# A change to a kernel

A Trainium2 kernel in raw Bass. Each change is traced through the code before it is run; then its result is given, and at the end why.

## The inputs

From the reference program:

~~~python
D_MODEL = 1024
BATCH = 1
SEQ = 256
DEPTH = 2
GRID_W = 64
CTX_LEN = 256
CONV_W = 256
CONV_K = 31
RET_HEADS = 6
RET_DK = 32
RET_DV = 64
RET_W = RET_HEADS * RET_DV
RET_CHUNK = 128
RET_GN_EPS = 1e-5
MLA_HEADS = 6
MLA_Q_RANK = 192
MLA_KV_RANK = 128
MLA_D_NOPE = 64
MLA_D_ROPE = 32
MLA_D_V = 64
MLA_W = MLA_HEADS * MLA_D_V
MLA_SCALE = (MLA_D_NOPE + MLA_D_ROPE) ** -0.5
Q_BLOCK = 128
MIX_W = CONV_W + RET_W + MLA_W
ROPE_DIM = 32
ROPE_PAIRS = ROPE_DIM // 4
ROPE_BASE = 10000.0
N_EXPERTS = 16
N_GROUPS = 4
EXPERTS_PER_GROUP = N_EXPERTS // N_GROUPS
TOP_K = 2
D_EXPERT = 256
EPS = 1e-6
IN_SIZES = (2 * CONV_W, RET_HEADS * RET_DK, RET_HEADS * RET_DK, RET_W, RET_W, RET_W,
            MLA_Q_RANK, MLA_KV_RANK, MLA_D_ROPE)
IN_COLS = 2 * CONV_W + 2 * RET_HEADS * RET_DK + 3 * RET_W + MLA_Q_RANK + MLA_KV_RANK + MLA_D_ROPE
kernel_name = "hymba_conv_retnet_mla_groupmoe_dit"
_drawn_inputs = setup_inputs
def setup_inputs(seed: int = 0) -> dict:
    key = jax.random.key(seed)
    ks = jax.random.split(key, 24)
    f32 = jnp.float32
    def nrm(k, shape, scale):
        return jax.random.normal(k, shape, f32) * scale
    D = D_MODEL
    return {
        "x": nrm(ks[0], (BATCH, SEQ, D), 1.0),
        "c": nrm(ks[1], (BATCH, D), 1.0),
        "ctx": nrm(ks[2], (BATCH, CTX_LEN, D), 1.0),
        "c_ctx": nrm(ks[3], (D,), 1.0),
        "ada_w": nrm(ks[4], (DEPTH, D, 6 * D), 0.5 * D ** -0.5),
        "ada_b": nrm(ks[5], (DEPTH, 6 * D), 0.02),
        "norm1_w": 1.0 + nrm(ks[6], (DEPTH, D), 0.05),
        "norm2_w": 1.0 + nrm(ks[7], (DEPTH, D), 0.05),
        "w_in": nrm(ks[8], (DEPTH, D, IN_COLS), D ** -0.5),
        "conv_dw": nrm(ks[9], (DEPTH, CONV_K, CONV_W), CONV_K ** -0.5),
        "conv_b": nrm(ks[10], (DEPTH, CONV_W), 0.02),
        "conv_ln_w": 1.0 + nrm(ks[11], (DEPTH, CONV_W), 0.05),
        "conv_ln_b": nrm(ks[12], (DEPTH, CONV_W), 0.02),
        "mla_q_norm_w": 1.0 + nrm(ks[13], (DEPTH, MLA_Q_RANK), 0.05),
        "mla_w_uq": nrm(ks[14], (DEPTH, MLA_Q_RANK, MLA_HEADS * (MLA_D_NOPE + MLA_D_ROPE)), MLA_Q_RANK ** -0.5),
        "mla_kv_norm_w": 1.0 + nrm(ks[15], (DEPTH, MLA_KV_RANK), 0.05),
        "mla_w_ukv": nrm(ks[16], (DEPTH, MLA_KV_RANK, MLA_HEADS * (MLA_D_NOPE + MLA_D_V)), MLA_KV_RANK ** -0.5),
        "w_out": nrm(ks[17], (DEPTH, MIX_W, D), MIX_W ** -0.5),
        "router_w": nrm(ks[18], (D, N_EXPERTS), D ** -0.5),
        "router_bias": nrm(ks[19], (N_EXPERTS,), 0.01),
        "moe_w_gate": nrm(ks[20], (DEPTH, N_EXPERTS, D, D_EXPERT), D ** -0.5),
        "moe_w_up": nrm(ks[21], (DEPTH, N_EXPERTS, D, D_EXPERT), D ** -0.5),
        "moe_w_down": nrm(ks[22], (DEPTH, N_EXPERTS, D_EXPERT, D), D_EXPERT ** -0.5),
        "final_norm_w": 1.0 + nrm(ks[23], (D,), 0.05),
    }
def setup_inputs(seed=0):
    import zlib
    import numpy as np
    out = dict(_drawn_inputs(seed))
    spreads = {}
    factors = {'conv_b': 8.0,
     'conv_ln_w': 2.747,
     'conv_ln_b': 5.76,
     'mla_q_norm_w': 8.0,
     'mla_kv_norm_w': 8.0}
    for name, (base, spread) in spreads.items():
        noise = np.random.default_rng([zlib.crc32(name.encode()), seed]).standard_normal(out[name].shape)
        drawn = base * np.exp(spread * noise) if base else spread * noise
        out[name] = __import__('jax').numpy.asarray(drawn.astype(out[name].dtype))
    for name, factor in factors.items():
        out[name] = (out[name] * factor).astype(out[name].dtype)
    return out
~~~

## The kernel

This version passes the check below. Parts that the changes do not touch are left out, as marked.

~~~python
from contextlib import ExitStack
import concourse.bass as bass
from concourse import mybir
P = 128
D = 1024
DEPTH = 2
SEQ = 256
NT = 4
KD = D // P
CONV_W, CONV_K = 256, 31
HEADS, RET_DK, RET_DV = 6, 32, 64
CHUNK_PAD = SEQ + CONV_K - 1
Q_RANK, KV_RANK, D_NOPE, D_ROPE, D_V = 192, 128, 64, 32, 64
D_QK = D_NOPE + D_ROPE
# ... lines 15 to 18 left out
QKW, VW = 2 * HEADS * RET_DK, HEADS * RET_DV
# ... lines 20 to 28 left out
AX_X = mybir.AxisListType.X
NQ = [4, 2]
CONV_U, QK_U, V_U, LAT_U, GF_U, GB_U = range(6)
UNIT_COLS = [(0, 512), (512, QKW), (896, VW), (2048, LATW), (1280, VW), (1664, VW)]
# ... lines 33 to 63 left out
def build(nc, dram, out):
# ... lines 65 to 68 left out
    ada_per_layer = 12
# ... lines 70 to 73 left out
    def before(l, per):
        return sum(per[:l])
    with ExitStack() as ctx:
# ... lines 77 to 80 left out
        ps = ctx.enter_context(nc.psum_tensor("ps", [P, 8, 512], F32))
# ... lines 82 to 92 left out
        stage = sb("stage", [P, 1536])
        tmp = sb("tmp", [P, 768])
        w_uq = sb("w_uq", [P, 2, HEADS * D_QK])
        w_ukv = sb("w_ukv", [P, HEADS * P])
        cqT = sb("cqT", [P, 2, 512])
        ckvT = sb("ckvT", [P, 512])
        sel = sb("sel", [P, 2, P])
        ident = sb("ident", [P, P])
# ... lines 101 to 104 left out
        c_pad = sb("c_pad", [P, KD, 32])
# ... lines 106 to 115 left out
        gn_rstd = sb("gn_rstd", [P, 2, 12])
        neg_max = sb("neg_max", [P, 2])
        prob_sum = sb("prob_sum", [P, NT, HEADS])
# ... lines 119 to 124 left out
        ada_bias = sb("ada_bias", [P, 2, 512])
# ... lines 126 to 128 left out
        retT = hT_buf[:, 0:HEADS * SEQ].rearrange("p (h n) -> p h n", h=HEADS)
# ... lines 130 to 142 left out
        qT = work1[0:D_QK, 0:HEADS * 512].rearrange("p (h n) -> p h n", h=HEADS)
        KT = mod[0:D_QK, 0:2, :, :].rearrange("p a b n -> p (a b n)")[:, 0:HEADS * 512].rearrange(
            "p (h n) -> p h n", h=HEADS)
# ... lines 146 to 151 left out
        probsT = work2[:, 1024:2048].rearrange("p (b n) -> p b n", b=2)
        y_moe = work2[:, 0:2048].rearrange("p (c n) -> p c n", c=2)
# ... lines 154 to 159 stand in the diff
        he_buf = work1[:, 512:1024].rearrange("p (b n) -> p b n", b=2)
        heT_buf = work1[:, 2 * D:2 * D + 512].rearrange("p (b n) -> p b n", b=2)
# ... lines 162 to 168 left out
        def mod_rows(l, a, u):
            if a == 0:
                held = (v_mla, o_mla)[u // 3][:, :, :].rearrange("p t n -> p (t n)")
                return held[:, u % 3 * 512:u % 3 * 512 + 512]
            if u >= 4:
                return gate_rows[:, u - 4, :]
            c0 = u * 512 if u < 3 else 2 * NT * VW
            return tokens[:, c0:c0 + 512]
# ... lines 177 to 189 left out
        s_ada_rows = sem("s_ada_rows")
# ... lines 191 to 218 left out
        s_cstd = sem("s_cstd")
# ... lines 220 to 222 left out
        s_mask = [sem("s_mask_f"), sem("s_mask_b")]
        s_ret_pv = [sem("s_ret_pv_f"), sem("s_ret_pv_b")]
        s_retT = sem("s_retT")
        s_retT_ps = sem("s_retT_ps")
        s_gn_y = sem("s_gn_y")
        s_gn_cent = sem("s_gn_cent")
        s_gn_sq = sem("s_gn_sq")
        s_gn_var = sem("s_gn_var")
        s_gn_rstd = sem("s_gn_rstd")
        s_gn_norm = sem("s_gn_norm")
        s_ret_out = sem("s_ret_out")
# ... lines 234 to 279 left out
        s_dve = sem("s_dve")
        s_pool = sem("s_pool")
# ... lines 282 to 288 stand in the diff
        def norm_base(l, a):
            return sum(NORM_TILES[:l]) + (0, 4, 4 + NQ[l])[a] if l < DEPTH else sum(NORM_TILES)
# ... lines 291 to 293 left out
        MLA_JOBS = [[("k", h) for h in range(HEADS)] + [("v", t) for t in range(NT)] +
                    [("q", t, half) for t in range(NQ[l]) for half in range(2)] for l in range(DEPTH)]
        per_mla = [len(j) for j in MLA_JOBS]
        ATTN = [[(t, h) for t in range(NQ[l]) for h in range(HEADS)] for l in range(DEPTH)]
        per_attn = [len(j) for j in ATTN]
        RET_PASSES = [NQ[l] // 2 for l in range(DEPTH)]
        per_ret = [HEADS * r for r in RET_PASSES]
# ... lines 301 to 305 left out
        def ended(gg, items, k, back):
            place = list(items).index(k) - back
# ... lines 308 to 323 left out
        def _(sp):
            def load_unit(n):
# ... lines 326 to 334 left out
                if u[0] == "ada":
# ... lines 336 to 340 left out
                    if b >= 2:
                        sp.wait_ge(s_ada_rows, b - 1)
# ... lines 343 to 346 left out
                elif u[0] == "in":
                    c0, w = UNIT_COLS[u[2]]
# ... lines 349 to 454 left out
        def tok(t):
            return slice(t * P, (t + 1) * P)
        def key_tile(s, slot):
            return 2 + slot if slot < 2 else 2 * s + slot - 2
        def in_group(n):
            return tmp[:, 700:700 + 4 * n].rearrange("p (t g) -> p t g", t=n)
# ... lines 461 to 464 left out
        def _(pe):
            T = nc.tensor
            def modulate(l, a, u):
                n = ada_at(l, a, u)
                w_wait(pe, unit_at[("ada", l, a, u)])
                w = unit_view(unit_at[("ada", l, a, u)])
                if n >= 2:
                    pe.wait_ge(s_ada_rows, n - 1)
# ... lines 473 to 479 stand in the diff
            def broadcast(l, a, u):
                pe.wait_ge(s_ada_rows, ada_at(l, a, u) + 1)
                for s in range(2):
                    if (l, a, u, s) in mod_at:
# ... lines 484 to 486 left out
                        T.matmul(ps[:, 2 + b % 2, :], sel[:, s, :], mod_rows(l, a, u),
                                 start=True, stop=True).then_inc(s_ada_bc, 1)
            def transpose_h(l, a, tiles):
                for t in tiles:
# ... lines 491 to 493 left out
                    for b in range(2):
                        if i >= 1:
                            pe.wait_ge(s_hT, 2 * (i - 1) + b + 1)
                        for j in range(4):
                            last = T.transpose(ps[:, 6 + b, j * P:(j + 1) * P], h[:, 4 * b + j, :], ident[:, :])
                        last.then_inc(s_hT_ps, 1)
            def project_conv(l):
# ... lines 501 to 504 left out
                pe.wait_ge(s_ada_rows, l * ada_per_layer + (6 if l else 4))
                pe.wait_ge(s_mod, mod_at[(l, 0, 4, 0)])
                width = NQ[l] * P
                for m in (2, 3, 0, 1):
                    for k in range(KD):
                        last = T.matmul(ps[:, m, 0:width], w[:, k, tok(m)], hT[:, k, 0:width],
                                        start=(k == 0), stop=(k == KD - 1))
                    last.then_inc(s_conv_ps, 1)
            def project(l, us):
                for i, (u, t) in enumerate(PROJ_JOBS[l]):
# ... lines 515 to 523 left out
                    for k in range(KD):
                        last = T.matmul(ps[:, 4 + j % 2, 0:UNIT_COLS[u][1]], hT[:, k, tok(t)], w[:, k, :],
# ... lines 526 to 550 left out
            def retention(l, s):
                r0 = before(l, per_ret) + s * HEADS
                def scores(h0):
                    pair = (h0, h0 + 1)
                    for h in pair:
# ... lines 556 to 558 left out
                        elif s == 1 and h < 2:
                            pe.wait_ge((s_ccent, s_cstd)[h], (2 * (l + 1), l + 1)[h])
                        else:
                            pe.wait_ge(s_mask[0], r - 1)
                            pe.wait_ge(s_mask[1], r - 1)
                    slots = range(4) if s == 0 else (2, 3)
                    for slot in slots:
                        for h in pair:
                            q0, side = 32 * (h % 4), h // 4
                            bank = 2 * (h % 2) + slot // 2 if s == 0 else h % 2
                            last = T.matmul(ps[:, bank, slot % 2 * SEQ:(slot % 2 + 1) * SEQ],
                                            qkT[q0:q0 + 32, 2 + side, tok(key_tile(s, slot))],
                                            qkT[q0:q0 + 32, side, s * SEQ:(s + 1) * SEQ], start=True, stop=True,
# ... lines 572 to 574 left out
                def sums(h):
                    r = r0 + h
                    steps = [(j, j) for j in range(2) if s == 0] + [(2, 3), (3, 2)]
                    for n, js in enumerate(steps):
                        for f, j in enumerate(js):
                            if n == 0:
                                pe.wait_ge(s_mask[f], r + 1)
                            cols = slice(0, SEQ) if n < len(steps) - 1 else tok(1 - f)
                            at = h % 2 * SEQ
                            last = T.matmul(ps[RET_DV * f:RET_DV * (f + 1), 4 + h // 2, at + cols.start:at + cols.stop],
                                            v_ret[:, key_tile(s, j), h * RET_DV:(h + 1) * RET_DV], masked[r % 2][:, f, j, cols],
                                            start=(n == 0), stop=(n == len(steps) - 1), tile_position=(0, RET_DV * f))
                            if n == len(steps) - 1:
                                last.then_inc(s_ret_pv[f], 1)
                if s == 0:
                    pe.wait_ge(s_ada_rows, l * ada_per_layer + 8)
# ... lines 591 to 595 left out
                else:
                    pe.wait_ge(s_gn_y, 4 * (before(l, RET_PASSES) + s))
                for h in range(0, HEADS, 2):
                    if h + 2 < HEADS:
# ... lines 600 to 602 left out
            def turn_retention(l, s):
                g = before(l, RET_PASSES) + s
# ... lines 605 to 612 stand in the diff
                    pe.wait_ge(s_mask[f], before(l, per_ret) + HEADS)
                pe.wait_ge(s_taps, 2 * CONV_K * (l + 1))
                for c in range(2):
                    last = T.matmul(ps[:, 0, 0:NQ[l] * P], ones_mean[:, :], acc[:, c, 0:NQ[l] * P],
                                    start=(c == 0), stop=(c == 1))
                last.then_inc(s_cmean_ps, 1)
            def conv_var(l):
                pe.wait_ge(s_csq, 2 * (l + 1))
                for c in range(2):
                    last = T.matmul(ps[:, 1, 0:NQ[l] * P], ones_mean[:, :], conv_sq[:, c, 0:NQ[l] * P],
                                    start=(c == 0), stop=(c == 1))
                last.then_inc(s_cvar_ps, 1)
            def mla_job(l, i):
                job = MLA_JOBS[l][i]
                j = before(l, per_mla) + i
                bank = 2 + j % 2
                if i >= 2:
                    pe.wait_ge(s_mla_sb, j - 1)
                if job[0] == "k":
                    h = job[1]
                    last = T.matmul(ps[0:D_NOPE, bank, :], w_ukv[:, h * P:h * P + D_NOPE], ckvT[:, :],
                                    start=True, stop=True)
                elif job[0] == "v":
                    vs = w_ukv[:, :].rearrange("p (h n) -> p h n", h=HEADS)[:, :, D_NOPE:]
                    last = T.matmul(ps[:, bank, 0:HEADS * D_V], ckvT[:, tok(job[1])], vs, start=True, stop=True)
                else:
                    _, t, half = job
                    for k in range(2):
                        last = T.matmul(ps[:, bank, 0:288], cqT[0:96, k, tok(t)],
                                        w_uq[0:96, k, half * 288:(half + 1) * 288], start=(k == 0), stop=(k == 1))
                last.then_inc(s_mla_ps, 1)
            def transpose_q(l, t):
                i = before(l, NQ) + t
                if t < 2:
                    pe.wait_ge(s_q_rope, 2 * l + t + 1)
# ... lines 648 to 658 stand in the diff
                items = ATTN[l]
                n0 = before(l, per_attn)
                pe.wait_ge(s_kr, l + 1)
                pe.wait_ge(s_mla_sb, before(l + 1, per_mla))
                pe.wait_ge(s_cstd, l + 1)
# ... lines 664 to 670 stand in the diff
                        pe.wait_ge(s_exp, n0 + i - 1)
                    keys = slice(0, 512) if t < 2 else slice(SEQ, 512)
                    T.matmul(ps[:, (n0 + i) % 2, 0:keys.stop - keys.start], qT[:, h, tok(t)], KT[:, h, keys],
                             start=True, stop=True).then_inc(s_score_ps, 1)
                def turn(i):
# ... lines 676 to 680 left out
                    for j in range(4 if t < 2 else 2):
                        last = T.transpose(ps[:, 2 + n % 2, tok(j)], probs[:, n % 2, tok(j)], ident[:, :])
                    last.then_inc(s_pT_ps, 1)
                def values(i):
                    t, h = items[i]
# ... lines 686 to 691 stand in the diff
                    last.then_inc(s_pv, 1)
                scores(0)
                for i in range(len(items)):
                    if i + 1 < len(items):
                        scores(i + 1)
# ... lines 697 to 702 stand in the diff
                pe.wait_ge(s_mod, mod_at[(l, 1, 4, 0)])
                for t in range(NQ[l]):
                    for b in range(2):
                        if b == 0:
                            pe.wait_ge(s_ret_out, i0 + t + 1)
# ... lines 708 to 712 left out
                        for j in range(3):
                            last = T.transpose(ps[:, 2 + b, tok(j)], o[:, tok(j)], ident[:, :])
# ... lines 715 to 717 left out
                for t in range(NQ[l]):
                    pe.wait_ge(s_oT, 2 * (i0 + t + 1))
                    for c in range(2):
# ... lines 721 to 726 left out
                        for k in range(KD):
                            lhs = convT[:, k, tok(t)] if k < 2 else oT[:, k - 2, tok(t)]
                            last = T.matmul(ps[:, 4 + c, :], lhs, w[:, k, :], start=(k == 0), stop=(k == KD - 1))
                        last.then_inc(s_out_ps, 1)
                        if l + 1 < DEPTH and 1 <= i <= 6:
                            modulate(l + 1, 0, i - 1)
# ... lines 733 to 739 left out
            def logits(l, t):
                pe.wait_ge(s_hT, 2 * (norm_base(l, 1) + t + 1))
                for k in range(KD):
                    last = T.matmul(ps[:, 2, t * N_EXPERTS:(t + 1) * N_EXPERTS], h2T[:, t % 2, k, :], router_w[:, k, :],
# ... lines 744 to 893 left out
            for u in range(4):
                modulate(0, 0, u)
# ... lines 896 to 899 left out
            for l in range(DEPTH):
# ... lines 901 to 908 left out
                if l == 0:
                    modulate(l, 0, 4)
                    modulate(l, 0, 5)
# ... lines 912 to 914 left out
                for u in (4, 5):
                    modulate(l, 1, u)
# ... lines 917 to 924 left out
                    mla_job(l, i)
                conv_var(l)
# ... lines 927 to 944 stand in the diff
                    broadcast(l, 1, u)
# ... lines 946 to 955 left out
        def _(act):
            S = nc.scalar
# ... lines 958 to 968 left out
            for dst, src in (
                (x[:, 0:2, :], dram["x"][0].rearrange("(t p) n -> p t n", p=P)),
                (x[:, 2:4, :], dram["ctx"][0].rearrange("(t p) n -> p t n", p=P)),
                (ident[:, :], dram["const_ident"]),
            ):
                act.dma_start(dst, src).then_inc(s_x, 16)
            def square_sums(l, a, tiles):
                for t in tiles:
# ... lines 977 to 979 left out
                    elif l:
# ... lines 981 to 983 left out
                    S.activation(square_junk, x[:, t, :], ACT.Square, accum_out=rstd[:, t:t + 1]).then_inc(s_sumsq, 1)
            def copy_hT(l, a, tiles):
                for t in tiles:
                    i = norm_base(l, a) + t
                    for b in range(2):
# ... lines 989 to 991 left out
                        dst = h2T[:, t % 2, 4 * b:4 * b + 4, :] if a else hT[:, 4 * b:4 * b + 4, tok(t)]
                        S.activation(dst, ps[:, 6 + b, :].rearrange("p (k n) -> p k n", k=4),
                                     ACT.Copy).then_inc(s_hT, 1)
            def project(l, us):
                dst = {QK_U: qk_tok, V_U: v_ret, LAT_U: lat_tok}
                for i, (u, t) in enumerate(PROJ_JOBS[l]):
# ... lines 998 to 1004 left out
                    if u in dst:
                        S.activation(dst[u][:, t, :], got, ACT.Copy).then_inc(s_proj, 1)
                    else:
                        S.activation(gate_act[:, u - GF_U, t, :], got, ACT.Silu).then_inc(s_proj, 1)
                    if u == LAT_U:
# ... lines 1010 to 1012 left out
                        if t < NQ[l]:
                            chain(S.activation(junk, lat_tok[:, t, 0:Q_RANK], ACT.Square,
                                               accum_out=lat_sumsq[:, t, 0:1]))
                        S.activation(junk[:, 0:KV_RANK], lat_tok[:, t, Q_RANK:Q_RANK + KV_RANK], ACT.Square,
                                     accum_out=lat_sumsq[:, t, 1:2]).then_inc(s_lat_sq, 1)
            def copy_qkT(l):
                for t in range(NT):
# ... lines 1020 to 1022 left out
                    S.activation(qkT[:, f0::2, tok(t)], got[:, f0::2, :], ACT.Copy).then_inc(s_qkT, 1)
                    S.activation(qkT[0:64, f0 + 1::2, tok(t)], got[0:64, f0 + 1::2, :], ACT.Copy).then_inc(s_qkT, 1)
            def copy_latT(l):
                act.wait_ge(s_small, 16 * N_SMALL * (l + 1))
                for t in range(NT):
                    act.wait_ge(s_latT_ps, NT * l + t + 1)
                    bank = 6 + t % 2
                    if t < NQ[l]:
                        for k in range(2):
                            S.activation(cqT[0:96, k, tok(t)], ps[0:96, bank, k * P:(k + 1) * P], ACT.Copy,
                                         scale=q_norm[0:96, k:k + 1]).then_inc(s_latT, 1)
                    S.activation(ckvT[:, tok(t)], ps[:, bank, 2 * P:3 * P], ACT.Copy,
                                 scale=kv_norm[:, 0:1]).then_inc(s_latT, 1)
                    S.activation(KT[D_NOPE:D_QK, 0, tok(t)], ps[0:D_ROPE, bank, 3 * P:4 * P], ACT.Copy).then_inc(s_latT, 1)
# ... lines 1037 to 1049 stand in the diff
                    for f in range(2):
                        act.wait_ge(s_ret_pv[f], before(l, per_ret) + HEADS * s + 2 * (b + 1))
                    S.activation(retT[:, 2 * b:2 * b + 2, :], ps[:, 4 + b, :].rearrange("p (h n) -> p h n", h=2),
                                 ACT.Copy).then_inc(s_retT, 1)
            def groupnorm_sq(l, s):
# ... lines 1055 to 1063 stand in the diff
                    act.wait_ge(s_ccent, 2 * l + c + 1)
                    S.activation(conv_sq[:, c, 0:NQ[l] * P], acc[:, c, 0:NQ[l] * P], ACT.Square).then_inc(s_csq, 1)
            def conv_std_act(l):
                act.wait_ge(s_cvar_ps, l + 1)
                S.activation(conv_std[:, 0:NQ[l] * P], ps[:, 1, 0:NQ[l] * P], ACT.Sqrt, bias=eps_col[:, 0:1]).then_inc(s_cstd, 1)
            def conv_out(l):
                for c in range(2):
                    act.wait_ge(s_cnorm, 2 * l + c + 1)
                    S.activation(convT[:, c, 0:NQ[l] * P], acc[:, c, 0:NQ[l] * P], ACT.Silu,
                                 scale=conv_vec[:, c, CONV_K + 1:CONV_K + 2], bias=conv_vec[:, c, CONV_K + 2:CONV_K + 3]).then_inc(s_convT, 1)
            def mla_copy(l, i):
                job = MLA_JOBS[l][i]
                j = before(l, per_mla) + i
                bank = 2 + j % 2
                act.wait_ge(s_mla_ps, j + 1)
                if job[0] == "k":
                    S.activation(KT[0:D_NOPE, job[1], :], ps[0:D_NOPE, bank, :], ACT.Copy).then_inc(s_mla_sb, 1)
                elif job[0] == "v":
                    S.activation(v_mla[:, job[1], :], ps[:, bank, 0:HEADS * D_V], ACT.Copy).then_inc(s_mla_sb, 1)
                else:
# ... lines 1084 to 1088 left out
                    S.activation(q_stage[:, t % 2, half * 288:(half + 1) * 288], ps[:, bank, 0:288],
                                 ACT.Copy).then_inc(s_mla_sb, 1)
            def copy_qT(l, t):
# ... lines 1092 to 1098 stand in the diff
                for i, (t, h) in enumerate(ATTN[l]):
                    n = n0 + i
                    w = 512 if t < 2 else SEQ
                    act.wait_ge(s_max, n + 1)
                    if i >= 2:
# ... lines 1104 to 1109 stand in the diff
                        i = 2 * (before(l, NQ) + t) + b
                        act.wait_ge(s_oT_ps, i + 1)
                        S.activation(oT[:, 3 * b:3 * b + 3, tok(t)],
                                     ps[:, 2 + b, 0:3 * P].rearrange("p (k n) -> p k n", k=3), ACT.Copy).then_inc(s_oT, 1)
            def experts(l):
                def slot_copy(g, r):
                    c, b = r // 2, r % 2
                    act.wait_ge(s_slotT_ps, 4 * (groups_before(l) + g) + r + 1)
                    S.activation(slot_hT[:, g % 2, c, 4 * b:4 * b + 4, :], ps[:, 3, :].rearrange("p (k n) -> p k n", k=4),
                                 ACT.Copy).then_inc(s_slotT, 1)
                def silu(g, items, k):
# ... lines 1121 to 1127 left out
                    S.activation(silu_buf[:, i % 2, :], ps[:, i % 2, 0:D_EXPERT], ACT.Silu).then_inc(s_silu, 1)
                def copy_heT(g, items, k):
# ... lines 1130 to 1136 left out
                    S.activation(heT_buf[:, i % 2, :], ps[:, 2, 0:D_EXPERT], ACT.Copy).then_inc(s_heT, 1)
# ... lines 1138 to 1172 left out
            for s in range(2):
                S.activation(c_pad[:, :, s], c_raw[:, s, :], ACT.Silu).then_inc(s_cpad, 1)
            act.wait_ge(s_x, 16 * N_X)
            for l in range(DEPTH):
                square_sums(l, 0, range(NT))
                copy_hT(l, 0, range(NT))
                for j in range(2):
                    act.wait_ge(s_conv_ps, 4 * l + j + 1)
                    S.activation(conv_sig[:, j, 0:NQ[l] * P], ps[:, 2 + j, 0:NQ[l] * P], ACT.Sigmoid).then_inc(s_sig, 1)
# ... lines 1182 to 1186 left out
                groupnorm_in(l, 0)
                conv_sq_act(l)
                for i in range(10):
                    mla_copy(l, i)
# ... lines 1191 to 1208 stand in the diff
                    square_sums(l, 1, [t])
                    if t:
# ... lines 1211 to 1213 left out
                S.activation(aff[:, 0:NQ[l], :], ps[:, 2, 0:NQ[l] * N_EXPERTS].rearrange("p (t n) -> p t n", n=N_EXPERTS),
# ... lines 1215 to 1218 left out
        def _(dve):
# ... lines 1220 to 1224 left out
                dve.wait_ge(s_dve, steps[0])
            def rows(l, a, u):
# ... lines 1227 to 1233 stand in the diff
                for s in range(2):
                    if (l, a, u, s) not in mod_at:
# ... lines 1236 to 1255 left out
            def glu(l):
# ... lines 1257 to 1260 left out
                for c in range(2):
                    V.tensor_tensor(conv_in[:, c, 0:n, CONV_K // 2:CONV_K // 2 + SEQ],
                                    ps[:, c, 0:n * SEQ].rearrange("p (s n) -> p s n", s=n),
                                    conv_sig[:, c, 0:n * SEQ].rearrange("p (s n) -> p s n", s=n),
                                    ALU.mult).then_inc(s_glu, 1)
            def rotate(view, t, heads, done, value):
                n = heads * D_ROPE
                straight = tmp[:, 0:n].rearrange("p (h r) -> p h r", h=heads)
                swapped = tmp[:, 384:384 + n].rearrange("p (h g b r) -> p h g b r", h=heads, g=2, b=2)
# ... lines 1270 to 1277 left out
                V.tensor_tensor(view, straight, tmp[:, 384:384 + n].rearrange("p (h r) -> p h r", h=heads),
# ... lines 1279 to 1296 left out
            def taps(l):
# ... lines 1298 to 1300 left out
                for k in range(CONV_K):
                    for c in range(2):
                        i = 2 * (CONV_K * l + k) + c
                        src = conv_in[:, c, 0:n, k:k + SEQ]
                        dst = acc[:, c, 0:n * SEQ].rearrange("p (s n) -> p s n", s=n)
# ... lines 1306 to 1311 left out
            def masks(l, s):
                k = RET_DK ** -0.5
                for h in range(HEADS):
                    r = before(l, per_ret) + s * HEADS + h
                    dve.wait_ge(s_ret_ps, r + 1)
                    far = [gamma(h) ** P, gamma(HEADS - 1 - h) ** P]
                    def own(slot):
                        bank = 2 * (h % 2) + slot // 2 if s == 0 else h % 2
                        return ps[:, bank, slot % 2 * SEQ:(slot % 2 + 1) * SEQ]
# ... lines 1321 to 1325 left out
                    whole = slice(0, SEQ)
                    if r >= 2:
                        dve.wait_ge(s_ret_pv[0], r - 1)
# ... lines 1329 to 1332 left out
                    decayed(0, 3, slice(P, SEQ), 0, 1.0).then_inc(s_mask[0], 1)
                    if r >= 2:
                        dve.wait_ge(s_ret_pv[1], r - 1)
                    if s == 0:
                        decayed(1, 0, whole, 0, 1.0)
# ... lines 1338 to 1357 stand in the diff
                                    ALU.mult).then_inc(s_gn_norm, 1)
            def conv_centre(l):
# ... lines 1360 to 1363 left out
            def conv_scale(l):
                n = NQ[l] * P
                dve.wait_ge(s_cstd, l + 1)
# ... lines 1367 to 1369 left out
            def rope_q(l, t):
                dve.wait_ge(s_mla_sb, before(l, per_mla) + 10 + 2 * (t + 1))
                rotate(q_stage[:, t, :].rearrange("p (h r) -> p h r", h=HEADS)[:, :, D_NOPE:], t, HEADS,
                       s_q_rope, 2 * l + t + 1)
            def attention(l):
                n0 = before(l, per_attn)
                items = ATTN[l]
                def row_max(i):
# ... lines 1378 to 1380 left out
                    V.tensor_reduce(neg_max[:, n % 2:n % 2 + 1], ps[:, n % 2, 0:512 if t < 2 else SEQ], AX_X, ALU.max,
                                    negate=True).then_inc(s_max, 1)
                def copy_pT(i):
                    t, h = items[i]
                    n = n0 + i
                    w = 512 if t < 2 else SEQ
# ... lines 1387 to 1390 left out
                def finish(i):
                    t, h = items[i]
                    if h < HEADS - 1:
# ... lines 1394 to 1396 left out
                    V.tensor_tensor(o_mla[:, t, :].rearrange("p (h n) -> p h n", h=HEADS),
                                    ps[:, 4 + t, 0:HEADS * D_V].rearrange("p (h n) -> p h n", h=HEADS),
                                    prob_sum[:, t, :].rearrange("p (h n) -> p h n", n=1).to_broadcast([P, HEADS, D_V]),
                                    ALU.mult).then_inc(s_mla_out, 1)
                row_max(0)
                for i in range(len(items)):
                    if i + 1 < len(items):
                        row_max(i + 1)
# ... lines 1405 to 1410 stand in the diff
                for t in range(NQ[l]):
                    for c in range(2):
# ... lines 1413 to 1418 left out
                        chain(V.tensor_tensor(tmp[:, 0:512], ps[:, 4 + c, :], mod[:, GATE_Q, t // 2, cols], ALU.mult))
                        V.tensor_tensor(x[:, t, cols], x[:, t, cols], tmp[:, 0:512], ALU.add).then_inc(s_x1, 1)
                        if l + 1 < DEPTH and 1 <= i <= 6:
                            rows(l + 1, 0, i - 1)
                    scale_tiles(l, 1, [t])
            def route(l):
                n = NQ[l]
                scr = tmp[:, :]
# ... lines 1427 to 1447 left out
                chain(V.tensor_reduce(score, pairs, AX_X, ALU.max))
                s4 = score.rearrange("p (t g) -> p t g", g=N_GROUPS)
                best = take([n])
                chain(V.tensor_reduce(best, s4, AX_X, ALU.max))
# ... lines 1452 to 1454 left out
                def first_best(values, top, k, out_mask):
                    chain(V.tensor_tensor(out_mask, values, spread(top, k), ALU.is_ge))
                    chain(V.tensor_tensor(out_mask, out_mask, ranks[:, :, 0:k].to_broadcast([P, n, k]), ALU.mult))
                    chain(V.tensor_reduce(top, out_mask, AX_X, ALU.max))
# ... lines 1459 to 1504 left out
            def experts(l):
# ... lines 1506 to 1544 left out
                if group_passes[l] > N_GROUPS:
                    over = dve.value_load(flags[0:1, 4:5], min_val=0, max_val=1)
                    with dve.If(over > 0):
                        dve.wait_ge(s_over_slot, 32)
                        cols = slot_tok[:, 0, :, D:SLOT_W].rearrange("p c (g e) -> p c e g", g=N_GROUPS)
                        V.tensor_reduce(over_gate, cols, AX_X, ALU.add).then_inc(s_over_gate, 1)
# ... lines 1551 to 1567 left out
            for u in range(4):
                rows(0, 0, u)
# ... lines 1570 to 1574 left out
            for l in range(DEPTH):
# ... lines 1576 to 1580 left out
                for u in (4, 5):
                    if l == 0:
                        rows(l, 0, u)
                for u in (4, 5):
                    bcast(l, 0, u)
                for u in (4, 5):
                    rows(l, 1, u)
                norm_latents(l)
                taps(l)
                masks(l, 0)
                conv_centre(l)
# ... lines 1592 to 1609 stand in the diff
                residual(l)
                route(l)
# ... lines 1612 to 1627 left out
        def _(pool):
# ... lines 1629 to 1690 left out
            G.memset(ada_bias[:, :, :], 0.0).then_inc(s_bias_zero, 1)
            G.memset(c_pad[:, :, :], 0.0).then_inc(s_ones, 1)
# ... lines 1693 to 1699 left out
            for l in range(DEPTH):
# ... lines 1701 to 1716 left out
                for s in range(RET_PASSES[l]):
                    g0 = 2 * (before(l, RET_PASSES) + s)
                    for i in range(2):
                        pool.wait_ge(s_gn_var, g0 + i + 1)
                        inverse_root(gn_rstd[:, i, :], RET_DV, GN_EPS).then_inc(s_gn_rstd, 1)
                    for i in range(2):
# ... lines 1723 to 1728 left out
                        G.tensor_tensor(gate_act[:, 0, t, :], gate_act[:, 0, t, :], gate_act[:, 1, t, :],
                                        ALU.add).then_inc(s_ret_out, 1)
# ... lines 1731 to 1733 left out
def _constants():
    import numpy as np
    ident = np.eye(P, dtype=np.float32)
# ... lines 1737 to 1778 left out
~~~

## The check

Each version is built for the chip and then run in the instruction-level simulator with its race detector on. The run must end, and the outputs must be finite and agree with the reference within bounds. A version can fail by a data race, a semaphore race, a deadlock, NaN or inf, wrong values, a read of memory that it has not written, or a refusal by the build. The simulator fills memory that was never written with NaN and refuses most reads of bytes that still belong to an earlier tile.

## Change 1, to the kernel above

~~~diff
--- before.py
+++ after.py
@@ -154,6 +154,8 @@
         qk_tok = stage[:, 0:NT * QKW].rearrange("p (t n) -> p t n", t=NT)
         lat_tok = stage[:, 0:NT * LATW].rearrange("p (t n) -> p t n", t=NT)
         gn_y = stage[:, 0:1536].rearrange("p (i g n) -> p i g n", i=2, g=12)
+        gn_squares = [v.rearrange("p (g n) -> p g n", g=12)
+                      for v in (tmp[:, :], cqT[:, :, :].rearrange("p k n -> p (k n)")[:, 0:768])]
         junk = o_mla[:, 0, 0:Q_RANK]
         square_junk = tmp[:, 0:512].bitcast(BF16)
         silu_buf = work1[:, 0:512].rearrange("p (b n) -> p b n", b=2)
@@ -282,7 +284,9 @@
         s_act = sem("s_act")
         slots = nc.dram_tensor("slots", (SLOTS, SLOT_W), F32, kind="Internal").ap()
         y_slots = nc.dram_tensor("y_slots", (SLOTS, D), F32, kind="Internal").ap()
-        RET_BANKS = [(7, 4), (5, 6)]
+        RET_BANKS = [((7, 0), (5, 0)), ((6, 0), (5, SEQ))]
+        MODULATE_AT = [(5, 7, 9, 14), (5, 7, 9, 11)]
+        NORM_AT = [[(0, 0, 2), (3, 1, 0), (5, 1, 1), (8, 1, 2)], [(1, 0, 0), (3, 0, 1), (6, 0, 2)]]
         N_COND, N_X, N_CONST = 3, 3, 7
         N_SMALL = 5
         NORM_TILES = [4 + NQ[0], 4 + NQ[1]]
@@ -473,7 +477,7 @@
                 for step in range(2):
                     for strip in range(4):
                         k = 2 * strip + step
-                        last = T.matmul(ps[32 * strip:32 * strip + 32, (4 if a and u < 4 else 0) + n % 2, :], c_pad[:, k, :], w[:, k, :],
+                        last = T.matmul(ps[32 * strip:32 * strip + 32, (6 if a and u < 4 else 0) + n % 2, :], c_pad[:, k, :], w[:, k, :],
                                         start=(step == 0), stop=(step == 1),
                                         tile_position=(0, 32 * strip))
                 last.then_inc(s_ada_part, 1)
@@ -605,8 +609,9 @@
                 pe.wait_ge(s_retT, 3 * (g + 1))
                 for i in range(2):
                     for h in range(HEADS):
-                        last = T.transpose(ps[:, RET_BANKS[i][h // 4], tok(h % 4)],
-                                           retT[:, h, tok(i)], ident[:, :])
+                        bank, c0 = RET_BANKS[i][h // 4]
+                        c0 += h % 4 * P
+                        last = T.transpose(ps[:, bank, c0:c0 + P], retT[:, h, tok(i)], ident[:, :])
                     last.then_inc(s_retT_ps, 1)
             def conv_mean(l):
                 for f in range(2):
@@ -648,11 +653,13 @@
                 else:
                     pe.wait_ge(s_mla_sb, before(l, per_mla) + 10 + 2 * (t + 1))
                 if t == 0:
-                    pe.wait_ge(s_gn_y, 4 * before(l + 1, RET_PASSES))
+                    pe.wait_ge(s_cstd, l + 1)
+                    for f in range(2):
+                        pe.wait_ge(s_mask[f], before(l + 1, per_ret))
                 else:
                     pe.wait_ge(s_qT, 2 * i)
                 for h in range(HEADS):
-                    last = T.transpose(ps[0:D_QK, 6 + h // 4, h % 4 * P:(h % 4 + 1) * P],
+                    last = T.transpose(ps[0:D_QK, h // 4, h % 4 * P:(h % 4 + 1) * P],
                                        q_stage[:, t % 2, h * D_QK:(h + 1) * D_QK], ident[:, :])
                 last.then_inc(s_qT_ps, 1)
             def attention(l):
@@ -664,7 +671,6 @@
                 for f in range(2):
                     pe.wait_ge(s_mask[f], before(l + 1, per_ret))
                 pe.wait_ge(s_qT, 2 * before(l + 1, NQ))
-                pe.wait_ge(s_ada_rows, ada_per_layer * (l + 1))
                 def scores(i):
                     t, h = items[i]
                     if i >= 2:
@@ -686,6 +692,10 @@
                     n = n0 + i
                     pe.wait_ge(s_pT, n + 1)
                     tiles = range(4) if t < 2 else range(2, 4)
+                    if i == HEADS:
+                        pe.wait_ge(s_gn_y, 4 * before(l + 1, RET_PASSES))
+                    if t >= 2 and h == 0:
+                        pe.wait_ge(s_ada_rows, ada_per_layer * (l + 1) - (3 - t))
                     for j, kt in enumerate(tiles):
                         last = T.matmul(ps[:, 4 + t, h * D_V:(h + 1) * D_V], probsT[:, n % 2, tok(j)],
                                         v_mla[:, kt, h * D_V:(h + 1) * D_V], start=(j == 0), stop=(kt == 3))
@@ -697,6 +707,10 @@
                     turn(i)
                     if i:
                         values(i - 1)
+                    if i in MODULATE_AT[l]:
+                        if i == MODULATE_AT[l][0]:
+                            pe.wait_ge(s_gn_y, 4 * before(l + 1, RET_PASSES))
+                        modulate(l, 1, MODULATE_AT[l].index(i))
                 values(len(items) - 1)
             def project_out(l):
                 i0 = before(l, NQ)
@@ -927,18 +941,13 @@
                 if RET_PASSES[l] == 2:
                     retention(l, 1)
                     turn_retention(l, 1)
-                pe.wait_ge(s_gn_y, 4 * before(l + 1, RET_PASSES))
                 for i in range(4):
                     mla_job(l, 10 + i)
-                for u in range(2):
-                    modulate(l, 1, u)
                 for t in range(NQ[l]):
                     transpose_q(l, t)
                     if t + 2 < NQ[l]:
                         mla_job(l, 14 + 2 * t)
                         mla_job(l, 15 + 2 * t)
-                for u in range(2, 4):
-                    modulate(l, 1, u)
                 attention(l)
                 pe.wait_ge(s_pT, before(l + 1, per_attn))
                 for u in range(4):
@@ -1037,13 +1046,14 @@
             def groupnorm_in(l, s):
                 g = before(l, RET_PASSES) + s
                 for i in range(2):
-                    act.wait_ge(s_retT_ps, 2 * g + i + 1)
+                    act.wait_ge(s_retT_ps, 2 * g + 2)
                     if g:
                         act.wait_ge(s_ret_out, 2 * (g - 1) + i + 1)
                     y = gn_y[:, i, :, :].rearrange("p (f h) n -> p h f n", f=2)
                     for b, (h0, h1) in enumerate(((0, 4), (4, 6))):
+                        bank, c0 = RET_BANKS[i][b]
                         S.activation(y[:, h0:h1, :, :],
-                                     ps[:, RET_BANKS[i][b], 0:(h1 - h0) * P].rearrange("p (h f n) -> p h f n", f=2, n=RET_DV),
+                                     ps[:, bank, c0:c0 + (h1 - h0) * P].rearrange("p (h f n) -> p h f n", f=2, n=RET_DV),
                                      ACT.Copy).then_inc(s_gn_y, 1)
             def copy_retention(l, s):
                 for b in range(3):
@@ -1055,9 +1065,9 @@
                 for i in range(2):
                     g = 2 * (before(l, RET_PASSES) + s) + i
                     act.wait_ge(s_gn_cent, g + 1)
-                    if g:
-                        act.wait_ge(s_gn_var, g)
-                    S.activation(tmp[:, :].rearrange("p (g n) -> p g n", g=12), gn_y[:, i, :, :],
+                    if g >= 2:
+                        act.wait_ge(s_gn_var, g - 1)
+                    S.activation(gn_squares[i], gn_y[:, i, :, :],
                                  ACT.Square).then_inc(s_gn_sq, 1)
             def conv_sq_act(l):
                 for c in range(2):
@@ -1092,7 +1102,7 @@
                 act.wait_ge(s_qT_ps, before(l, NQ) + t + 1)
                 for b, n in ((0, 4), (1, 2)):
                     S.activation(qT[:, 4 * b:4 * b + n, tok(t)],
-                                 ps[0:D_QK, 6 + b, 0:n * P].rearrange("p (h n) -> p h n", h=n),
+                                 ps[0:D_QK, b, 0:n * P].rearrange("p (h n) -> p h n", h=n),
                                  ACT.Copy, scale=MLA_SCALE).then_inc(s_qT, 1)
             def softmax(l):
                 n0 = before(l, per_attn)
@@ -1104,6 +1114,10 @@
                         act.wait_ge(s_pT_ps, n - 1)
                     S.activation(probs[:, n % 2, 0:w], ps[:, n % 2, 0:w], ACT.Exp, bias=neg_max[:, n % 2:n % 2 + 1],
                                  accum_out=prob_sum[:, t, h:h + 1]).then_inc(s_exp, 1)
+                    if (i, 1, 0) in NORM_AT[l]:
+                        groupnorm_in(l, 1)
+                    if (i, RET_PASSES[l] - 1, 0) in NORM_AT[l]:
+                        groupnorm_sq(l, RET_PASSES[l] - 1)
             def copy_oT(l):
                 for t in range(NQ[l]):
                     for b in range(2):
@@ -1191,18 +1205,16 @@
                 conv_std_act(l)
                 if RET_PASSES[l] == 2:
                     copy_retention(l, 1)
-                    groupnorm_sq(l, 0)
                 conv_out(l)
-                if RET_PASSES[l] == 2:
-                    groupnorm_in(l, 1)
                 for i in range(4):
                     mla_copy(l, 10 + i)
-                groupnorm_sq(l, RET_PASSES[l] - 1)
                 for t in range(NQ[l]):
                     copy_qT(l, t)
                     if t + 2 < NQ[l]:
                         mla_copy(l, 14 + 2 * t)
                         mla_copy(l, 15 + 2 * t)
+                if RET_PASSES[l] == 2:
+                    groupnorm_sq(l, 0)
                 softmax(l)
                 copy_oT(l)
                 for t in range(NQ[l]):
@@ -1227,7 +1239,7 @@
                 n = ada_at(l, a, u)
                 dve.wait_ge(s_ada_part, n + 1)
                 dve.wait_ge(s_bias[n % 2], 16 * (n // 2 + 1))
-                V.tensor_tensor(mod_rows(l, a, u), ps[:, (4 if a and u < 4 else 0) + n % 2, :], ada_bias[:, n % 2, :],
+                V.tensor_tensor(mod_rows(l, a, u), ps[:, (6 if a and u < 4 else 0) + n % 2, :], ada_bias[:, n % 2, :],
                                 ALU.add).then_inc(s_ada_rows, 1)
             def bcast(l, a, u):
                 q, half = MOD_UNITS[u]
@@ -1338,20 +1350,20 @@
                         decayed(1, 1, whole, 0, far[1])
                     decayed(1, 3, whole, P, 1.0)
                     decayed(1, 2, slice(0, P), SEQ, 1.0).then_inc(s_mask[1], 1)
-            def groupnorm(l, s):
+            def groupnorm(l, s, stage):
                 g0 = 2 * (before(l, RET_PASSES) + s)
-                for i in range(2):
+                for i in range(2 if stage == 0 else 0):
                     dve.wait_ge(s_gn_y, 2 * (g0 + i + 1))
                     chain(V.tensor_reduce(gn_mean[:, i, :], gn_y[:, i, :, :], AX_X, ALU.add))
                     chain(V.tensor_scalar(gn_mean[:, i, :], gn_mean[:, i, :], 1.0 / RET_DV, None, ALU.mult))
                     V.tensor_tensor(gn_y[:, i, :, :], gn_y[:, i, :, :],
                                     gn_mean[:, i, :].rearrange("p (g n) -> p g n", n=1).to_broadcast([P, 12, RET_DV]),
                                     ALU.subtract).then_inc(s_gn_cent, 1)
-                for i in range(2):
+                for i in range(2 if stage == 1 else 0):
                     dve.wait_ge(s_gn_sq, g0 + i + 1)
-                    V.tensor_reduce(gn_rstd[:, i, :], tmp[:, :].rearrange("p (g n) -> p g n", g=12), AX_X,
+                    V.tensor_reduce(gn_rstd[:, i, :], gn_squares[i], AX_X,
                                     ALU.add).then_inc(s_gn_var, 1)
-                for i in range(2):
+                for i in range(2 if stage == 2 else 0):
                     dve.wait_ge(s_gn_rstd, g0 + i + 1)
                     V.tensor_tensor(gn_y[:, i, :, :], gn_y[:, i, :, :],
                                     gn_rstd[:, i, :].rearrange("p (g n) -> p g n", n=1).to_broadcast([P, 12, RET_DV]),
@@ -1405,6 +1417,17 @@
                     copy_pT(i)
                     if i:
                         finish(i - 1)
+                    for item, s, stage in NORM_AT[l]:
+                        if item == i:
+                            groupnorm(l, s, stage)
+                    if i in MODULATE_AT[l]:
+                        u = MODULATE_AT[l].index(i)
+                        if u == 0:
+                            for f in range(2):
+                                dve.wait_ge(s_ret_pv[f], before(l + 1, per_ret))
+                        elif u == 3:
+                            dve.wait_ge(s_ret_out, 2 * before(l + 1, RET_PASSES))
+                        rows(l, 1, u)
                 finish(len(items) - 1)
             def residual(l):
                 dve.wait_ge(s_oT_ps, 2 * before(l + 1, NQ))
@@ -1592,18 +1615,11 @@
                 if RET_PASSES[l] == 2:
                     masks(l, 1)
                 conv_scale(l)
-                if RET_PASSES[l] == 2:
-                    groupnorm(l, 0)
                 for t in range(2):
                     rope_q(l, t)
-                for f in range(2):
-                    dve.wait_ge(s_ret_pv[f], before(l + 1, per_ret))
-                for u in range(2):
-                    rows(l, 1, u)
-                groupnorm(l, RET_PASSES[l] - 1)
-                dve.wait_ge(s_ret_out, 2 * before(l + 1, RET_PASSES))
-                for u in range(2, 4):
-                    rows(l, 1, u)
+                if RET_PASSES[l] == 2:
+                    for stage in range(2):
+                        groupnorm(l, 0, stage)
                 attention(l)
                 for u in range(4):
                     bcast(l, 1, u)
~~~

### Trace

1. The diff, hunk by hunk.
 - `gn_squares`: two [P,12,64] views, `tmp` and the first 768 of 1024 columns of `cqT`.
 - `RET_BANKS` becomes (bank, column) pairs on banks 7, 5, 6, 5. New schedule tables `MODULATE_AT` and `NORM_AT`.
 - `modulate` and `rows`: banks 6/7 for a=1, u<4 (were 4/5).
 - `turn_retention`, `groupnorm_in`: new bank/column; the ACT wait becomes `2 * g + 2`.
 - `transpose_q`, `copy_qT`: banks 0/1 (were 6/7), with new waits on `s_cstd` and `s_mask`.
 - PE `attention`: loses the `s_ada_rows` wait, gains waits in `values`, gains `modulate` calls.
 - `groupnorm_sq`: destination `gn_squares[i]`, wait `s_gn_var >= g - 1`.
 - ACT and DVE: groupnorm is split into stages, some of them inside the attention loop; the `rows` calls move there too.

2. `turn_retention`. For i=0, h=0..3 go to bank 7 columns 0:512 and h=4,5 to bank 5 columns 0:256. For i=1, h=0..3 go to bank 6 and h=4,5 to bank 5 columns 256:512. Ranges are disjoint. Do banks 5 and 6 still hold the sums of `sums(h)`? `pe.wait_ge(s_retT, 3 * (g + 1))` says all three ACT copies are complete. Bank 5 now carries both i; could ACT read i=0 while PE writes i=1 there? `act.wait_ge(s_retT_ps, 2 * g + 2)` holds ACT until both are written. By the Trainium skill's PSUM page, a start clears bits and not data, so the first half survives.

3. Pass s=1 in layer 0 reuses 4..7: `pe.wait_ge(s_gn_y, 4 * (before(l, RET_PASSES) + s))` = 4 precedes its sums, so pass 0 has been read. Pass 1's transposes now remain in 5, 6, 7 until ACT item 3. Who writes those banks meanwhile? `mla_job` uses 2/3, `transpose_q` 0/1, scores 0/1, `turn` 2/3, `values` t=0 bank 4. `values(6)` enters bank 5 and waits `s_gn_y` 8; `modulate` at i=5 waits the same. Bank 4 itself was freed by the `s_retT` wait. These banks are covered.

4. `transpose_q` on banks 0/1. The last readers there are masks (`s_mask` to before(l+1, per_ret) = 12, then 18) and conv mean/var. Does `s_cstd` cover the mean read in bank 0? `conv_var` waits `s_csq`, whose ACT squares wait `s_ccent`, and the std follows `conv_var`; so yes. Later t wait `s_qT` 2*i. `scores(0)` then comes behind `s_qT, 2 * before(l + 1, NQ)`, so the ACT reads are finished.

5. `modulate` against `values` in layer 0. Issue order makes (0,1,0..3) n = 8, 9, 10, 11, hence banks 6, 7, 6, 7. `values` for t=2 uses bank 6, t=3 bank 7. values(12) runs in loop 13 and waits 12-1 = 11, that is rows n=10 read; u=2 was issued at loop 9. The u=3 call at loop 14 writes bank 7; values(18) in loop 19 waits 12. Within the sequence u=2 waits `s_ada_rows` 9, so row 8 has left bank 6. In layer 1 n = 20..23 use the same banks, and t is only 0 and 1.

6. Deadlock in layer 0. Before attention, DVE runs `rope_q`, stage 0, then stage 1, which waits `s_gn_sq`. ACT reaches `groupnorm_sq(0,0)` after the `copy_qT` calls; those need PE transposes, which need `s_q_rope` from DVE instructions placed earlier. No circle.
 At item 0 DVE does stage 2, and Pool gives `s_ret_out` 1, 2. At item 3 ACT has done exp 3, then `groupnorm_in(0,1)` needs that `s_ret_out`, then `groupnorm_sq` needs `s_gn_cent` 3. DVE at item 3 first does row_max(4), whose score waits `s_exp` 3, and copy_pT(3), which needs exp 3. Both are behind ACT's current place. Stage 0 then runs from `s_gn_y`, so ACT resumes.
 DVE item 5: stage 1 from `s_gn_sq`, then rows u=0 from PE loop 5. Item 8: stage 2. Item 14: u=3 waits `s_ret_out` 4, which follows item 8. All sources are earlier.

7. Deadlock in layer 1. RET_PASSES is 1, so (1,0,0) matches the second test at ACT i=1 and the first test matches nothing; `groupnorm_in(1,0)` stays before. DVE stages fall at 1, 3, 6; `s_ret_out` 6 for u=3 at item 11 follows stage 2 at 6. Items run 0..11, so `MODULATE_AT` ends on the last trip.

8. `gn_squares[1]` over `cqT`: could PE still read `cqT` for q jobs? In layer 0 ACT has done every `mla_copy` of q jobs, each behind `act.wait_ge(s_mla_ps, j + 1)`. In layer 1 the write comes after exp 1, later still. Overwrite of squares: g=2 waits var 1 (`tmp` read), g=3 waits 2 (`cqT` read), g=4 waits 3, g=5 waits 4: exactly two back, same slot. Next layer's `copy_latT` follows later `s_max` waits, after DVE's reduction. Its values are rewritten for t<2 before layer 1's q jobs read them.

9. `tmp`: does DVE scratch collide with ACT's square? `rotate` is the DVE user nearby; `rope_q` precedes stage 0, whose `s_gn_cent` gates the ACT write. The reduction ends before `residual` uses `tmp`. Lines 1387-1390 and 1394-1396 are left out.

10. `gn_y` and `gn_rstd`: `groupnorm_in(0,1)` waits `s_ret_out` for Pool's use. `gn_rstd` pass 1 is written at item 5, after stage 2 of pass 0 at item 0, behind DVE's `chain` waits of stage 0 at item 3. Stage 2 reads centred data reached through `s_gn_cent`, ACT, `s_gn_sq`, so the Vector page's read-after-write warning is met by a semaphore.

11. `rows` destinations. u=0..2 fill `tokens` 0:1536, the size NT*VW of `v_ret`; u=3 starts at 3072. Formerly u=2 also followed `s_ret_out`; of these two waits only `s_ret_pv` now precedes it. Columns 1024:1536 fit in a 1536-wide `v_ret` at the start of `tokens`, consistent with the waits for u=0 and u=1; the view's line is left out. u=3 keeps `s_ret_out`. Rows were already live across attention, so attention does not overwrite `tokens`.

12. Removed `s_ada_rows` wait in attention: it held banks 4/5, now not used by `modulate`. Ada weights now live into the item loop; unit order on PE is unchanged. SP's bias for b=10 waits row 8, at DVE item 5, and no attention item needs other weights. `unit_view` is left out.

13. Names: `for stage in range(2)` makes `stage` local to the DVE body. Printed DVE code uses `gn_y` and other views made outside, not `stage` itself. Left-out DVE lines are unseen. Operand legality: ACT and DVE on SBUF/PSUM, fp32, 768 = 12*64; shapes match.

14. Weighing: no fault found on printed lines. The riskiest new access is `modulate` in banks 6/7 while pass 1's transposes and later `values` t=2,3 share them; `pe.wait_ge(s_gn_y, 4 * before(l + 1, RET_PASSES))` and the `s_ada_rows` wait at h == 0 close it. Forecast: the version should pass, with residual doubt from hidden aliases.

Verdict before the run: it passes the check (chance of passing: 82 in 100).

### Result

The version passed the check.

## Why change 1 passed

A near version deadlocked:

~~~text
DeadlockException: Deadlock detected!
simulate(): machine quiescent with 38 timeline(s) still parked — deadlock:
  core 0 I-1179: parked on SemWait { wait: SyncWait { sync_type: semaphore, id: 157, ant_name: Some("s_gn_y"), wait_mode: sem_ge_imm, wait_value: Some(8), wait_reg: None }, receive_overhead_ns: 29 }
  core 0 I-128: parked on SemWait { wait: SyncWait { sync_type: semaphore, id: 118, ant_name: Some("s_ada_rows"), wait_mode: sem_ge_imm, wait_value: Some(9), wait_reg: None }, receive_overhead_ns: 0 }
[cut]
~~~

From that version to this one:

~~~diff
--- before.py
+++ after.py
@@ -155,4 +155,6 @@
         lat_tok = stage[:, 0:NT * LATW].rearrange("p (t n) -> p t n", t=NT)
         gn_y = stage[:, 0:1536].rearrange("p (i g n) -> p i g n", i=2, g=12)
+        gn_squares = [v.rearrange("p (g n) -> p g n", g=12)
+                      for v in (tmp[:, :], cqT[:, :, :].rearrange("p k n -> p (k n)")[:, 0:768])]
         junk = o_mla[:, 0, 0:Q_RANK]
         square_junk = tmp[:, 0:512].bitcast(BF16)
@@ -283,5 +285,5 @@
         slots = nc.dram_tensor("slots", (SLOTS, SLOT_W), F32, kind="Internal").ap()
         y_slots = nc.dram_tensor("y_slots", (SLOTS, D), F32, kind="Internal").ap()
-        RET_BANKS = [(7, 4), (5, 6)]
+        RET_BANKS = [((7, 0), (5, 0)), ((6, 0), (5, SEQ))]
         MODULATE_AT = [(5, 7, 9, 14), (5, 7, 9, 11)]
         NORM_AT = [[(0, 0, 2), (3, 1, 0), (5, 1, 1), (8, 1, 2)], [(1, 0, 0), (3, 0, 1), (6, 0, 2)]]
@@ -608,6 +610,7 @@
                 for i in range(2):
                     for h in range(HEADS):
-                        last = T.transpose(ps[:, RET_BANKS[i][h // 4], tok(h % 4)],
-                                           retT[:, h, tok(i)], ident[:, :])
+                        bank, c0 = RET_BANKS[i][h // 4]
+                        c0 += h % 4 * P
+                        last = T.transpose(ps[:, bank, c0:c0 + P], retT[:, h, tok(i)], ident[:, :])
                     last.then_inc(s_retT_ps, 1)
             def conv_mean(l):
@@ -690,6 +693,6 @@
                     pe.wait_ge(s_pT, n + 1)
                     tiles = range(4) if t < 2 else range(2, 4)
-                    if i in (0, HEADS):
-                        pe.wait_ge(s_gn_y, 4 * before(l + 1, RET_PASSES) - (2 if i == 0 and RET_PASSES[l] == 1 else 0))
+                    if i == HEADS:
+                        pe.wait_ge(s_gn_y, 4 * before(l + 1, RET_PASSES))
                     if t >= 2 and h == 0:
                         pe.wait_ge(s_ada_rows, ada_per_layer * (l + 1) - (3 - t))
@@ -1044,11 +1047,12 @@
                 g = before(l, RET_PASSES) + s
                 for i in range(2):
-                    act.wait_ge(s_retT_ps, 2 * g + i + 1)
+                    act.wait_ge(s_retT_ps, 2 * g + 2)
                     if g:
                         act.wait_ge(s_ret_out, 2 * (g - 1) + i + 1)
                     y = gn_y[:, i, :, :].rearrange("p (f h) n -> p h f n", f=2)
                     for b, (h0, h1) in enumerate(((0, 4), (4, 6))):
+                        bank, c0 = RET_BANKS[i][b]
                         S.activation(y[:, h0:h1, :, :],
-                                     ps[:, RET_BANKS[i][b], 0:(h1 - h0) * P].rearrange("p (h f n) -> p h f n", f=2, n=RET_DV),
+                                     ps[:, bank, c0:c0 + (h1 - h0) * P].rearrange("p (h f n) -> p h f n", f=2, n=RET_DV),
                                      ACT.Copy).then_inc(s_gn_y, 1)
             def copy_retention(l, s):
@@ -1062,7 +1066,7 @@
                     g = 2 * (before(l, RET_PASSES) + s) + i
                     act.wait_ge(s_gn_cent, g + 1)
-                    if g:
-                        act.wait_ge(s_gn_var, g)
-                    S.activation(tmp[:, :].rearrange("p (g n) -> p g n", g=12), gn_y[:, i, :, :],
+                    if g >= 2:
+                        act.wait_ge(s_gn_var, g - 1)
+                    S.activation(gn_squares[i], gn_y[:, i, :, :],
                                  ACT.Square).then_inc(s_gn_sq, 1)
             def conv_sq_act(l):
@@ -1358,5 +1362,5 @@
                 for i in range(2 if stage == 1 else 0):
                     dve.wait_ge(s_gn_sq, g0 + i + 1)
-                    V.tensor_reduce(gn_rstd[:, i, :], tmp[:, :].rearrange("p (g n) -> p g n", g=12), AX_X,
+                    V.tensor_reduce(gn_rstd[:, i, :], gn_squares[i], AX_X,
                                     ALU.add).then_inc(s_gn_var, 1)
                 for i in range(2 if stage == 2 else 0):
~~~

The easiest place to break is `values(0)`, which PE issues in loop 1. In the near version `if i in (0, HEADS)` made it wait for `s_gn_y` 8 in layer 0, because `RET_BANKS = [(7, 4), (5, 6)]` left transposes in bank 4, where `values` writes for t=0. Increments 5 to 8 come from `groupnorm_in(l, 1)`, which ACT reaches only after exp 3. Exp 3 needs `scores(3)`, which PE issues in loop 2, behind the parked wait. I-1179, waiting for `s_gn_y` 8, is likely this wait. I-128, waiting for `s_ada_rows` 9, is likely the SP bias load, starved because DVE never reaches `rows` at item 5.

Now the transposes use banks 5, 6 and 7, so `if i == HEADS` suffices: `values(6)` is issued in loop 7, after `scores(3)`. Sharing bank 5 is why ACT waits `2 * g + 2`.

By the code, a second circle stood behind the first (not run). With one `tmp` buffer, the square for g=3 at ACT item 3 waited for `s_gn_var` 3. DVE gives that at item 5, after `copy_pT(4)`, which needs exp 4 behind ACT's wait. With `gn_squares`, `act.wait_ge(s_gn_var, g - 1)` asks for 2, already reached before attention.

The deciding rule, from the code: a wait must not need an increment that lies behind it through another in-order queue.

On a chip. No chip run of this version is shown, and a pass in the simulator leaves that open.

The trace in hindsight. The forecast was right. Steps 3 and 6 decided it: bank 4 was already freed by `s_retT`, and every source of the waits at items 3, 5, 8 and 14 lies earlier. Step 6 named only `s_gn_cent` for the squares at item 3. The `s_gn_var` values 1 to 4 stand in step 8, recounted there for overwriting and not for a circle, although they are what keeps ACT moving. Steps 9, 11, 12 and 13 rested partly on left-out lines: DVE scratch in `tmp`, the view of `v_ret`, `unit_view`, and unseen uses of `stage`. The pass settles those for this simulator check only.

To carry over. When normalisation work moves into an item loop shared by several in-order queues, find for each wait the item that issues its increment, and check that this item does not itself need work queued behind the wait. A scratch buffer reused between two squares brings in such a wait as well.
